# A change to a kernel

A Trainium2 kernel in Tile. Each change is traced through the code before it is run; then its result is given, and at the end why.

## The inputs

From the reference program:

~~~python
D_MODEL = 4096
BATCH = 1
SEQ = 512
DEPTH = 1
N_MIXERS = 2
HEAD_DIM = 64
N_Q_HEADS = D_MODEL // HEAD_DIM
N_KV_HEADS = N_Q_HEADS // 8
GROUP = N_Q_HEADS // N_KV_HEADS
ATTN_INNER = N_Q_HEADS * HEAD_DIM
KV_DIM = N_KV_HEADS * HEAD_DIM
ATTN_IN_COLS = 2 * ATTN_INNER + 2 * KV_DIM
WINDOW = 128
BLOCK = 128
CONV_INNER = D_MODEL
CONV_WIDTH = 31
CONV_IN_COLS = 3 * CONV_INNER
N_ATTN_LAYERS = (DEPTH + N_MIXERS - 1) // N_MIXERS
N_CONV_LAYERS = DEPTH // N_MIXERS
EPS = 1e-5
kernel_name = "hybrid_swa_sink_conformer_conv"
_drawn_inputs = setup_inputs
def setup_inputs(seed: int = 0) -> dict:
    key = jax.random.key(seed)
    ks = jax.random.split(key, 18)
    nrm = jax.random.normal
    NA, NC = N_ATTN_LAYERS, N_CONV_LAYERS
    return {
        "x": nrm(ks[0], (BATCH, SEQ, D_MODEL), jnp.float32),
        "norm_g": 1.0 + 0.01 * nrm(ks[1], (DEPTH, D_MODEL), jnp.float32),
        "attn_w_in": nrm(ks[2], (NA, D_MODEL, ATTN_IN_COLS), jnp.float32) * D_MODEL ** -0.5,
        "attn_b_in": 0.01 * nrm(ks[3], (NA, ATTN_IN_COLS), jnp.float32),
        "attn_sinks": 0.5 * nrm(ks[4], (NA, N_Q_HEADS), jnp.float32),
        "attn_w_out": nrm(ks[5], (NA, ATTN_INNER, D_MODEL), jnp.float32) * ATTN_INNER ** -0.5,
        "attn_b_out": 0.01 * nrm(ks[6], (NA, D_MODEL), jnp.float32),
        "conv_w_in": nrm(ks[7], (NC, D_MODEL, CONV_IN_COLS), jnp.float32) * D_MODEL ** -0.5,
        "conv_b_in": 0.01 * nrm(ks[8], (NC, CONV_IN_COLS), jnp.float32),
        "conv_dw_w": nrm(ks[9], (NC, CONV_WIDTH, CONV_INNER), jnp.float32) * CONV_WIDTH ** -0.5,
        "conv_dw_b": 0.01 * nrm(ks[10], (NC, CONV_INNER), jnp.float32),
        "conv_ln_g": 1.0 + 0.01 * nrm(ks[11], (NC, CONV_INNER), jnp.float32),
        "conv_ln_b": 0.01 * nrm(ks[12], (NC, CONV_INNER), jnp.float32),
        "conv_w_out": nrm(ks[13], (NC, CONV_INNER, D_MODEL), jnp.float32) * CONV_INNER ** -0.5,
        "conv_b_out": 0.01 * nrm(ks[14], (NC, D_MODEL), jnp.float32),
        "final_g": 1.0 + 0.01 * nrm(ks[15], (D_MODEL,), jnp.float32),
    }
def setup_inputs(seed=0):
    import zlib
    import numpy as np
    out = dict(_drawn_inputs(seed))
    spreads = {}
    factors = {'norm_g': 8.0,
     'attn_b_in': 8.0,
     'attn_sinks': 64.0,
     'attn_b_out': 200.0,
     'final_g': 180.856}
    for name, (base, spread) in spreads.items():
        noise = np.random.default_rng([zlib.crc32(name.encode()), seed]).standard_normal(out[name].shape)
        drawn = base * np.exp(spread * noise) if base else spread * noise
        out[name] = __import__('jax').numpy.asarray(drawn.astype(out[name].dtype))
    for name, factor in factors.items():
        out[name] = (out[name] * factor).astype(out[name].dtype)
    return out
~~~

## The kernel

This version passes the check below.

~~~python
from contextlib import ExitStack
import concourse.bass as bass
import concourse.tile as tile
from concourse import mybir
from concourse.masks import make_identity
from concourse._compat import with_exitstack
F32 = mybir.dt.float32
F32R = mybir.dt.float32r
I32 = mybir.dt.int32
AF = mybir.ActivationFunctionType
ALU = mybir.AluOpType
AX = mybir.AxisListType
P = 128
D = 4096
S = 512
HD = 64
NH = 64
NG = 8
KT = D // P
NB = S // P
KC = 4
NC = KT // KC
TPG = 9
NT = NG * TPG
CW = 512
NCC = D // CW
EPS = 1e-5
SCALE = HD ** -0.5
BIG = -3.0e38
RAW = 5
WB = 4
@with_exitstack
def hybrid_block_kernel(
    ctx: ExitStack,
    tc: tile.TileContext,
    x: bass.AP,
    xT: bass.AP,
    norm_g: bass.AP,
    w_in: bass.AP,
    b_in: bass.AP,
    sinks: bass.AP,
    w_out: bass.AP,
    b_out: bass.AP,
    final_g: bass.AP,
    out: bass.AP,
):
    nc = tc.nc
    PS = bass.MemoryType.PSUM
    const = ctx.enter_context(tc.tile_pool(name="const", bufs=1))
    ps_m = ctx.enter_context(tc.tile_pool(name="ps_m", bufs=4, space=PS))
    wpool = ctx.enter_context(tc.tile_pool(name="wpool", bufs=1))
    xg = ctx.enter_context(tc.tile_pool(name="xg", bufs=1))
    small = ctx.enter_context(tc.tile_pool(name="small", bufs=1))
    dram = ctx.enter_context(tc.tile_pool(name="dram", bufs=1, space=bass.MemoryType.DRAM))
    ident = const.tile([P, P], F32, name="ident")
    make_identity(nc, ident)
    mask = const.tile([P, 2, P], F32, name="mask")
    nc.gpsimd.memset(mask, 1.0)
    nc.gpsimd.affine_select(
        out=mask, in_=mask, pattern=[[0, 2], [-1, P]], compare_op=ALU.is_ge,
        fill=0.0, base=0, channel_multiplier=1,
    )
    ones = const.tile([P, P], F32, name="ones")
    nc.vector.memset(ones, 1.0)
    gcol = const.tile([P, KT], F32, name="gcol")
    nc.gpsimd.dma_start(gcol, norm_g)
    bcol = const.tile([P, NT], F32, name="bcol")
    nc.gpsimd.dma_start(bcol, b_in)
    sink = const.tile([P, NH], F32, name="sink")
    nc.gpsimd.dma_start(sink, sinks.broadcast_to([P, NH]))
    nsink = const.tile([P, NH], F32, name="nsink")
    nc.vector.tensor_scalar_mul(nsink, sink, -1.0)
    rbc = const.tile([P, S], F32, name="rbc")
    def mm(*a, **k):
        tc.keep_in_program_order(nc.tensor.matmul(*a, **k))
    def tr(*a, **k):
        tc.keep_in_program_order(nc.tensor.transpose(*a, **k))
    clock = [0, 0]
    due = []
    def at(slot, fn):
        due.append((slot, len(due), fn))
    def tick():
        clock[0] += 1
        for item in sorted(d for d in due if d[0] <= clock[0]):
            due.remove(item)
            item[2]()
    gT = dram.tile([KT, P, S], F32, name="gT")
    def split(src, hi, lo):
        nc.scalar.copy(hi, src)
        nc.vector.tensor_tensor(lo, src, hi.bitcast(F32), op=ALU.subtract)
    def rsqrt(v, y, n):
        a = small.tile([P, n], F32, name="rs_a", tag="rs_a", bufs=2)
        nc.scalar.activation(a, v, AF.Sqrt)
        nc.vector.reciprocal(y, a)
        nc.vector.tensor_tensor(a, y, y, op=ALU.mult)
        nc.vector.tensor_tensor(a, a, v, op=ALU.mult)
        nc.vector.tensor_scalar(a, a, -0.5, 1.5, op0=ALU.mult, op1=ALU.add)
        nc.vector.tensor_tensor(y, y, a, op=ALU.mult)
    def load_w(src):
        raw = wpool.tile([P, CW], F32, name="raw", tag="raw", bufs=RAW)
        nc.sync.dma_start(raw, src)
        hi = wpool.tile([P, CW], F32R, name="whi", tag="whi", bufs=WB)
        lo = wpool.tile([P, CW], F32R, name="wlo", tag="wlo", bufs=WB)
        split(raw, hi, lo)
        return hi, lo
    HS = S // 2
    KG = 8
    gs = {}
    yacc = [None, None]
    def load_g(half, kc):
        gh = xg.tile([P, KG, HS], F32R, name=f"gh{half}_{kc}", tag="hi", bufs=8)
        gl = xg.tile([P, KG, HS], F32R, name=f"gl{half}_{kc}", tag="lo", bufs=8)
        gs[half, kc] = gh, gl
        for j in range(0, KG, 2):
            raw = wpool.tile([P, 2, HS], F32, name="graw", tag="raw", bufs=RAW)
            kt = kc * KG + j
            nc.sync.dma_start(
                raw, gT[kt:kt + 2, :, half * HS:(half + 1) * HS].rearrange("k p s -> p k s")
            )
            split(raw, gh[:, j:j + 2, :], gl[:, j:j + 2, :])
    def mm_out(half, cc):
        for tb in range(2):
            yacc[tb] = ps_m.tile([P, CW], F32, name="acc")
        for kt in range(KT):
            if kt == 18 and (half, cc) == (0, 0):
                load_g(0, 3)
            if kt == 8 and half == 0 and 2 <= cc < 6:
                load_g(1, cc - 2)
            wh, wl = load_w(w_out[cc, kt])
            for tb in range(2):
                ts = slice(tb * P, (tb + 1) * P)
                h, l = (t[:, kt % KG, ts] for t in gs[half, kt // KG])
                mm(yacc[tb], h, wh, start=(kt == 0), stop=False)
                mm(yacc[tb], h, wl, start=False, stop=False)
                mm(yacc[tb], l, wh, start=False, stop=(kt == KT - 1))
            if kt % 2:
                tick()
    with ExitStack() as ph:
        att = ph.enter_context(tc.tile_pool(name="att", bufs=1))
        ps_s = ph.enter_context(tc.tile_pool(name="ps_s", bufs=2, space=PS))
        ps_t = ph.enter_context(tc.tile_pool(name="ps_t", bufs=1, space=PS))
        ps_o = ph.enter_context(tc.tile_pool(name="ps_o", bufs=1, space=PS))
        xh = [None] * NC
        xl = [None] * NC
        def load_x(kc):
            xh[kc] = xg.tile([P, KC, S], F32R, name=f"xh{kc}", tag="hi", bufs=8)
            xl[kc] = xg.tile([P, KC, S], F32R, name=f"xl{kc}", tag="lo", bufs=8)
            for j in range(KC):
                kt = kc * KC + j
                raw = wpool.tile([P, S], F32, name="xraw", tag="raw", bufs=RAW)
                nc.sync.dma_start(raw, xT[kt])
                nc.scalar.activation(xh[kc][:, j, :], raw, AF.Copy, scale=gcol[:, kt:kt + 1])
                nc.vector.scalar_tensor_tensor(
                    xl[kc][:, j, :], raw, gcol[:, kt:kt + 1], xh[kc][:, j, :].bitcast(F32),
                    op0=ALU.mult, op1=ALU.subtract,
                )
        def mm_chunk(acc, t, kc):
            wh, wl = load_w(w_in[t, kc])
            for j in range(KC):
                h, l = wh[:, j * P:(j + 1) * P], wl[:, j * P:(j + 1) * P]
                xhj, xlj = xh[kc][:, j, :], xl[kc][:, j, :]
                mm(acc, h, xhj, start=(kc == 0 and j == 0), stop=False)
                mm(acc, h, xlj, start=False, stop=False)
                mm(acc, l, xhj, start=False, stop=(kc == NC - 1 and j == KC - 1))
        def scaled(acc, tag="tmp"):
            t = att.tile([P, S], F32, name=tag, tag=tag, bufs=2)
            nc.vector.tensor_tensor(t, acc, rbc, op=ALU.mult)
            return t
        def norm_row():
            W = 512
            ssq = small.tile([P, NB, D // W], F32, name="ssq")
            for b in range(NB):
                for c in range(D // W):
                    xr = att.tile([P, W], F32, name="xr", tag="tmp", bufs=2)
                    nc.gpsimd.dma_start(xr, x[b * P:(b + 1) * P, c * W:(c + 1) * W])
                    nc.scalar.activation(xr, xr, AF.Square, accum_out=ssq[:, b, c:c + 1])
            v = small.tile([P, NB], F32, name="v4")
            nc.vector.tensor_reduce(v, ssq, axis=AX.X, op=ALU.add)
            nc.vector.tensor_scalar(v, v, 1.0 / D, EPS, op0=ALU.mult, op1=ALU.add)
            r = small.tile([P, NB], F32, name="r4")
            rsqrt(v, r, NB)
            pr = ps_t.tile([P, S], F32, name="pr", tag="pt")
            for b in range(NB):
                rb = small.tile([P, P], F32, name="rb", tag="rb", bufs=2)
                nc.vector.tensor_scalar_mul(rb, ones, r[:, b:b + 1])
                mm(pr[:, b * P:(b + 1) * P], rb, ident, start=True, stop=True)
            nc.vector.tensor_copy(rbc, pr)
        def kv_tile(g, acc):
            t = g * TPG
            b = bcol[:, t:t + 1]
            tmp = scaled(acc)
            kh = att.tile([P, S], F32R, name="kh", tag="kh", bufs=1)
            kl = att.tile([P, S], F32R, name="kl", tag="kl", bufs=1)
            nc.scalar.activation(kh[0:HD], tmp[0:HD], AF.Identity, bias=b[0:HD])
            nc.vector.scalar_tensor_tensor(
                kl[0:HD], tmp[0:HD], b[0:HD], kh[0:HD].bitcast(F32), op0=ALU.add, op1=ALU.subtract
            )
            nc.scalar.copy(kh[HD:P], kh[0:HD].bitcast(F32))
            nc.vector.tensor_copy(kl[HD:P], kl[0:HD].bitcast(F32))
            vT = att.tile([P, S], F32, name="vT", tag="tmp", bufs=2)
            nc.scalar.activation(vT[HD:P], tmp[HD:P], AF.Identity, bias=b[HD:P])
            vv = att.tile([P, NB, 2, HD], F32R, name="vv", tag="vv", bufs=2)
            def values():
                pv = ps_t.tile([P, NB, HD], F32, name="pv", tag="pt")
                for n in range(NB):
                    tr(pv[:, n, :], vT[HD:P, n * P:(n + 1) * P], ident[HD:P, HD:P])
                nc.scalar.copy(vv[:, :, 0, :], pv)
                nc.vector.tensor_tensor(
                    vv[:, :, 1, :], pv, vv[:, :, 0, :].bitcast(F32), op=ALU.subtract
                )
            at(clock[0] + 2, values)
            return kh, kl, vv
        def q_tile(g, p, acc):
            t = g * TPG + 1 + 2 * p
            b = bcol[:, t:t + 1]
            tmp = scaled(acc)
            q2 = att.tile([P, 2, S], F32R, name="q2", tag="q2", bufs=2)
            lo, hi = slice(0, HD), slice(HD, P)
            for h, own, other in ((0, lo, hi), (1, hi, lo)):
                nc.scalar.activation(q2[own, h, :], tmp[own], AF.Identity, bias=b[own])
                nc.vector.scalar_tensor_tensor(
                    q2[other, h, :], tmp[own], b[own], q2[own, h, :].bitcast(F32),
                    op0=ALU.add, op1=ALU.subtract,
                )
            return q2
        def scores(g, p, n, q2, kh, kl):
            hh = g * NG + 2 * p
            ps = ps_s.tile([P, 2, 2, P], F32, name="ps")
            for h in range(2):
                qb = q2[:, h, n * P:(n + 1) * P]
                o = ps[:, h, :, :] if n else ps[:, h, 1, :]
                ks = slice((n - 1) * P, (n + 1) * P) if n else slice(0, P)
                mm(o, qb, kh[:, ks], start=True, stop=False)
                mm(o, qb, kl[:, ks], start=False, stop=True)
            sm = ps[:, :, 0, :]
            if n == 0:
                nc.vector.memset(sm, BIG)
            nc.vector.copy_predicated(sm, mask.bitcast(I32), ps[:, :, 1, :])
            nm = small.tile([P, 2], F32, name="nm", tag="nm", bufs=3)
            nc.vector.tensor_reduce(nm, sm, axis=AX.X, op=ALU.max, negate=True)
            nc.vector.scalar_tensor_tensor(
                nm, nm, SCALE, nsink[:, hh:hh + 2], op0=ALU.mult, op1=ALU.min
            )
            es = small.tile([P, 2], F32, name="es", tag="es", bufs=3)
            nc.vector.tensor_tensor(es, nm, sink[:, hh:hh + 2], op=ALU.add)
            pr = att.tile([P, 2, P], F32, name="prob", tag="prob", bufs=3)
            den = small.tile([P, 2], F32, name="den", tag="den", bufs=3)
            for h in range(2):
                nc.scalar.activation(
                    pr[:, h, :], ps[:, h, 0, :], AF.Exp, bias=nm[:, h:h + 1], scale=SCALE,
                    accum_out=den[:, h:h + 1],
                )
            nc.scalar.activation(es, es, AF.Exp)
            nc.vector.tensor_tensor(den, den, es, op=ALU.add)
            nc.vector.reciprocal(den, den)
            for h in range(2):
                nc.vector.tensor_scalar_mul(pr[:, h, :], pr[:, h, :], den[:, h:h + 1])
            return pr
        def turn(n, pr):
            pt = ps_t.tile([P, 2, P], F32, name="pt", tag="pt")
            for h in range(2):
                tr(pt[:, h, :], pr[:, h, :], ident)
            ph_ = att.tile([P, 2, P], F32R, name="ph", tag="ph", bufs=2)
            pl_ = att.tile([P, 2, P], F32, name="pl", tag="pl", bufs=2)
            nc.scalar.copy(ph_, pt)
            nc.vector.tensor_tensor(pl_, pt, ph_.bitcast(F32), op=ALU.subtract)
            parts = []
            for cur in ((True, False) if n else (True,)):
                for src in (ph_.bitcast(F32), pl_):
                    w = att.tile([P, 2, P], F32R, name="pw", tag="pw", bufs=8)
                    nc.gpsimd.affine_select(
                        out=w, in_=src, fill=0.0,
                        pattern=[[0, 2], [1 if cur else -1, P]],
                        compare_op=ALU.is_ge if cur else ALU.is_gt,
                        base=0, channel_multiplier=-1 if cur else 1,
                    )
                    parts.append((n if cur else n - 1, w))
            return parts
        def attend(po, parts, vv):
            for i, (blk, w) in enumerate(parts):
                mm(po, vv[:, blk, :, :], w, start=(i == 0), stop=(i == len(parts) - 1))
        LAG, STEP = 2, 3
        def pair(g, p, q2, kh, kl, vv, then):
            o = att.tile([P, S], F32, name="o", tag="o", bufs=2)
            lo, hi = slice(0, HD), slice(HD, P)
            po = [None]
            def first(n):
                pr = scores(g, p, n, q2, kh, kl)
                at(clock[0] + LAG, lambda: second(n, pr))
            def second(n, pr):
                parts = turn(n, pr)
                at(clock[0] + LAG, lambda: third(n, parts))
            def third(n, parts):
                if n % 2 == 0:
                    po[0] = ps_o.tile([P, 2, 2, P], F32, name="po")
                attend(po[0][:, n % 2], parts, vv)
                if n % 2 == 0:
                    return
                ov = o.rearrange("p (m n q) -> p m n q", m=NB // 2, q=P)[:, n // 2]
                for h, own, other in ((0, lo, hi), (1, hi, lo)):
                    ot = att.tile([P, 2, P], F32, name="ot", tag="ot", bufs=2)
                    nc.scalar.copy(ot[own], po[0][other, :, h, :])
                    nc.vector.tensor_tensor(ov[own], po[0][own, :, h, :], ot[own], op=ALU.add)
                if n == NB - 1:
                    then(o)
            for n in range(NB):
                clock[1] = max(clock[1] + STEP, clock[0] + LAG)
                at(clock[1], lambda n=n: first(n))
        def gate(g, p, acc):
            t = g * TPG + 2 + 2 * p
            z = scaled(acc, "z")
            nc.scalar.activation(z, z, AF.Silu, bias=bcol[:, t:t + 1])
            return z
        def finish(g, p, o, z):
            nc.vector.tensor_tensor(o, o, z, op=ALU.mult)
            nc.gpsimd.dma_start(gT[g * 4 + p], o)
        class Group:
            pass
        def evacuate(t, acc):
            g, i = divmod(t, TPG)
            if i == 0:
                st.kv = kv_tile(g, acc)
                return
            p = (i - 1) // 2
            have = st.have.setdefault(t - (i - 1) % 2, {})
            def both(**k):
                have.update(k)
                if len(have) == 2:
                    finish(g, p, have["o"], have["z"])
            if i % 2:
                pair(g, p, q_tile(g, p, acc), *st.kv, lambda o: both(o=o))
            else:
                both(z=gate(g, p, acc))
        st = Group()
        st.have = {}
        NPRE = 4
        accs = [ps_m.tile([P, S], F32, name="acc") for _ in range(NPRE)]
        for kc in range(NC):
            load_x(kc)
            for t in range(NPRE):
                mm_chunk(accs[t], t, kc)
        norm_row()
        for t in range(NPRE):
            evacuate(t, accs[t])
        for t in range(NPRE, NT):
            acc = ps_m.tile([P, S], F32, name="acc")
            for kc in range(NC):
                mm_chunk(acc, t, kc)
                if t == NT - 1 and 0 < kc < 4:
                    load_g(0, kc - 1)
                tick()
            evacuate(t, acc)
        mm_out(0, 0)
        while due:
            tick()
    outp = ctx.enter_context(tc.tile_pool(name="outp", bufs=1))
    for half in range(2):
        ys = [outp.tile([P, D], F32, name=f"y{tb}", tag="y", bufs=2) for tb in range(2)]
        ssq = [small.tile([P, NCC], F32, name=f"sq{tb}", tag="sq", bufs=4) for tb in range(2)]
        for cc in range(NCC):
            cs = slice(cc * CW, (cc + 1) * CW)
            bo = outp.tile([P, CW], F32, name="bo", tag="bo", bufs=2)
            nc.gpsimd.dma_start(bo, b_out[:, cs].broadcast_to([P, CW]))
            fg = outp.tile([P, CW], F32, name="fg", tag="fg", bufs=2)
            nc.gpsimd.dma_start(fg, final_g[:, cs].broadcast_to([P, CW]))
            xbs = []
            for tb in range(2):
                r0 = half * HS + tb * P
                xb = outp.tile([P, CW], F32, name="xb", tag="xb", bufs=3)
                nc.gpsimd.dma_start(xb, x[r0:r0 + P, cs])
                nc.gpsimd.tensor_tensor(xb, xb, bo, op=ALU.add)
                xbs.append(xb)
            if (half, cc) != (0, 0):
                mm_out(half, cc)
            for tb in range(2):
                y = ys[tb][:, cs]
                nc.vector.tensor_tensor(xbs[tb], yacc[tb], xbs[tb], op=ALU.add)
                nc.vector.tensor_tensor(y, xbs[tb], fg, op=ALU.mult)
                nc.scalar.activation(
                    xbs[tb], xbs[tb], AF.Square, accum_out=ssq[tb][:, cc:cc + 1]
                )
        for tb in range(2):
            r0 = half * HS + tb * P
            v = small.tile([P, 1], F32, name="v1", tag="v1", bufs=2)
            nc.vector.tensor_reduce(v, ssq[tb], axis=AX.X, op=ALU.add)
            nc.vector.tensor_scalar(v, v, 1.0 / D, EPS, op0=ALU.mult, op1=ALU.add)
            r = small.tile([P, 1], F32, name="r1", tag="r1", bufs=2)
            rsqrt(v, r, 1)
            for c in range(4):
                cs = slice(c * (D // 4), (c + 1) * (D // 4))
                if c % 2:
                    nc.scalar.mul(ys[tb][:, cs], ys[tb][:, cs], r)
                else:
                    nc.vector.tensor_scalar_mul(ys[tb][:, cs], ys[tb][:, cs], r)
                nc.sync.dma_start(out[r0:r0 + P, cs], ys[tb][:, cs])
def _columns():
    cols = []
    for g in range(NG):
        cols += range(D + g * HD, D + (g + 1) * HD)
        cols += range(D + NG * HD + g * HD, D + NG * HD + (g + 1) * HD)
        for p in range(4):
            c = g * 512 + p * P
            cols += range(c, c + P)
            cols += range(D + 2 * NG * HD + c, D + 2 * NG * HD + c + P)
    return cols
def kernel(x, norm_g, attn_w_in, attn_b_in, attn_sinks, attn_w_out, attn_b_out, final_g, **_):
    import numpy as np
    import concourse.bacc as bacc
    from concourse.bass_utils import run_bass_kernel_spmd
    cols = _columns()
    x2 = np.ascontiguousarray(x[0])
    w = np.asarray(attn_w_in)[0][:, cols]
    arrays = {
        "x": x2,
        "xT": np.ascontiguousarray(x2.T).reshape(KT, P, S),
        "norm_g": np.ascontiguousarray(np.asarray(norm_g)[0].reshape(KT, P).T),
        "w_in": np.ascontiguousarray(
            w.reshape(NC, KC, P, NT, P).transpose(3, 0, 2, 1, 4)
        ).reshape(NT, NC, P, KC * P),
        "b_in": np.ascontiguousarray(np.asarray(attn_b_in)[0][cols].reshape(NT, P).T),
        "sinks": np.ascontiguousarray(np.asarray(attn_sinks)[0])[None],
        "w_out": np.ascontiguousarray(
            np.asarray(attn_w_out)[0].reshape(KT, P, NCC, CW).transpose(2, 0, 1, 3)
        ),
        "b_out": np.ascontiguousarray(np.asarray(attn_b_out)[0])[None],
        "final_g": np.ascontiguousarray(final_g)[None],
    }
    nc = bacc.Bacc("TRN2", target_bir_lowering=False, num_devices=1)
    args = [
        nc.dram_tensor(f"in_{k}", a.shape, mybir.dt.from_np(a.dtype), kind="ExternalInput").ap()
        for k, a in arrays.items()
    ]
    y = nc.dram_tensor("out_y", (S, D), F32, kind="ExternalOutput").ap()
    with tile.TileContext(nc, schedule_with_timeline_sim=True) as tc:
        hybrid_block_kernel(tc, *args, y)
    r = run_bass_kernel_spmd(nc, [{f"in_{k}": a for k, a in arrays.items()}], core_ids=[0])
    return r.results[0]["out_y"].reshape(1, S, D)
~~~

## The check

Each version is built for the chip and then run in the instruction-level simulator with its race detector on. The run must end, and the outputs must be finite and agree with the reference within bounds. A version can fail by a data race, a semaphore race, a deadlock, NaN or inf, wrong values, a read of memory that it has not written, or a refusal by the build. The simulator fills memory that was never written with NaN and refuses most reads of bytes that still belong to an earlier tile. Tile gives a tile its slot at its first write; tiles of one tag take their slots in the order in which the code first writes them, while other ready work may be reordered; a deadlock over slots is found when the kernel is built.

## Change 1, to the kernel above

~~~diff
--- before.py
+++ after.py
@@ -22,13 +22,16 @@
 NC = KT // KC
 TPG = 9
 NT = NG * TPG
+QH = P // 2
+TILES = ("kv", "q0", "q1", "z0", "q2", "z1", "q3", "z2", "z3")
 CW = 512
 NCC = D // CW
 EPS = 1e-5
 SCALE = HD ** -0.5
 BIG = -3.0e38
-RAW = 5
+RAW = 6
 WB = 4
+HOLD = 16
 @with_exitstack
 def hybrid_block_kernel(
     ctx: ExitStack,
@@ -54,22 +57,30 @@
     dram = ctx.enter_context(tc.tile_pool(name="dram", bufs=1, space=bass.MemoryType.DRAM))
     ident = const.tile([P, P], F32, name="ident")
     make_identity(nc, ident)
-    mask = const.tile([P, 2, P], F32, name="mask")
+    mask = const.tile([P, 2, QH], F32, name="mask")
     nc.gpsimd.memset(mask, 1.0)
-    nc.gpsimd.affine_select(
-        out=mask, in_=mask, pattern=[[0, 2], [-1, P]], compare_op=ALU.is_ge,
-        fill=0.0, base=0, channel_multiplier=1,
-    )
+    for h in range(2):
+        rows = mask[h * QH:(h + 1) * QH]
+        nc.gpsimd.affine_select(
+            out=rows, in_=rows, pattern=[[0, 2], [-1, QH]], compare_op=ALU.is_ge,
+            fill=0.0, base=0, channel_multiplier=1,
+        )
     ones = const.tile([P, P], F32, name="ones")
-    nc.vector.memset(ones, 1.0)
+    nc.vector.memset(ones, 0.0)
+    nc.scalar.activation(ones, ones, AF.Exp)
     gcol = const.tile([P, KT], F32, name="gcol")
-    nc.gpsimd.dma_start(gcol, norm_g)
+    nc.sync.dma_start(gcol, norm_g)
     bcol = const.tile([P, NT], F32, name="bcol")
     nc.gpsimd.dma_start(bcol, b_in)
-    sink = const.tile([P, NH], F32, name="sink")
-    nc.gpsimd.dma_start(sink, sinks.broadcast_to([P, NH]))
-    nsink = const.tile([P, NH], F32, name="nsink")
+    sink = const.tile([P, NH // 2], F32, name="sink")
+    for h in range(2):
+        nc.gpsimd.dma_start(
+            sink[h * QH:(h + 1) * QH], sinks[h:h + 1].broadcast_to([QH, NH // 2])
+        )
+    nsink = const.tile([P, NH // 2], F32, name="nsink")
     nc.vector.tensor_scalar_mul(nsink, sink, -1.0)
+    nbcol = const.tile([P, NT], F32, name="nbcol")
+    nc.vector.tensor_scalar_mul(nbcol, bcol, -1.0)
     rbc = const.tile([P, S], F32, name="rbc")
     def mm(*a, **k):
         tc.keep_in_program_order(nc.tensor.matmul(*a, **k))
@@ -106,35 +117,35 @@
     HS = S // 2
     KG = 8
     gs = {}
-    yacc = [None, None]
-    def load_g(half, kc):
-        gh = xg.tile([P, KG, HS], F32R, name=f"gh{half}_{kc}", tag="hi", bufs=8)
-        gl = xg.tile([P, KG, HS], F32R, name=f"gl{half}_{kc}", tag="lo", bufs=8)
-        gs[half, kc] = gh, gl
-        for j in range(0, KG, 2):
-            raw = wpool.tile([P, 2, HS], F32, name="graw", tag="raw", bufs=RAW)
-            kt = kc * KG + j
-            nc.sync.dma_start(
-                raw, gT[kt:kt + 2, :, half * HS:(half + 1) * HS].rearrange("k p s -> p k s")
+    def load_g(half, i):
+        kc, j = divmod(2 * i, KG)
+        if j == 0:
+            gs[half, kc] = (
+                xg.tile([P, KG, HS], F32R, name=f"gh{half}_{kc}", tag="hi", bufs=8),
+                xg.tile([P, KG, HS], F32R, name=f"gl{half}_{kc}", tag="lo", bufs=8),
             )
-            split(raw, gh[:, j:j + 2, :], gl[:, j:j + 2, :])
-    def mm_out(half, cc):
-        for tb in range(2):
-            yacc[tb] = ps_m.tile([P, CW], F32, name="acc")
+        gh, gl = gs[half, kc]
+        raw = wpool.tile([P, 2, HS], F32, name="graw", tag="raw", bufs=RAW)
+        kt = 2 * i
+        nc.sync.dma_start(
+            raw, gT[kt:kt + 2, :, half * HS:(half + 1) * HS].rearrange("k p s -> p k s")
+        )
+        split(raw, gh[:, j:j + 2, :], gl[:, j:j + 2, :])
+    def mm_out(half, cc, beside=None):
+        acc = [ps_m.tile([P, CW], F32, name="acc") for _ in range(2)]
         for kt in range(KT):
-            if kt == 18 and (half, cc) == (0, 0):
-                load_g(0, 3)
-            if kt == 8 and half == 0 and 2 <= cc < 6:
-                load_g(1, cc - 2)
+            for fn in (beside or {}).get(kt, ()):
+                fn()
             wh, wl = load_w(w_out[cc, kt])
             for tb in range(2):
-                ts = slice(tb * P, (tb + 1) * P)
-                h, l = (t[:, kt % KG, ts] for t in gs[half, kt // KG])
-                mm(yacc[tb], h, wh, start=(kt == 0), stop=False)
-                mm(yacc[tb], h, wl, start=False, stop=False)
-                mm(yacc[tb], l, wh, start=False, stop=(kt == KT - 1))
-            if kt % 2:
-                tick()
+                mm_block(acc[tb], half, kt, tb, wh, wl)
+        return acc
+    def mm_block(acc, half, kt, tb, wh, wl):
+        ts = slice(tb * P, (tb + 1) * P)
+        h, l = (t[:, kt % KG, ts] for t in gs[half, kt // KG])
+        mm(acc, h, wh, start=(kt == 0), stop=False)
+        mm(acc, h, wl, start=False, stop=False)
+        mm(acc, l, wh, start=False, stop=(kt == KT - 1))
     with ExitStack() as ph:
         att = ph.enter_context(tc.tile_pool(name="att", bufs=1))
         ps_s = ph.enter_context(tc.tile_pool(name="ps_s", bufs=2, space=PS))
@@ -166,14 +177,13 @@
             t = att.tile([P, S], F32, name=tag, tag=tag, bufs=2)
             nc.vector.tensor_tensor(t, acc, rbc, op=ALU.mult)
             return t
+        ssq = small.tile([P, NB, NC], F32, name="ssq")
+        def squares(b, c):
+            W = D // NC
+            xr = att.tile([P, W], F32, name="xr", tag="tmp", bufs=2)
+            nc.gpsimd.dma_start(xr, x[b * P:(b + 1) * P, c * W:(c + 1) * W])
+            nc.scalar.activation(xr, xr, AF.Square, accum_out=ssq[:, b, c:c + 1])
         def norm_row():
-            W = 512
-            ssq = small.tile([P, NB, D // W], F32, name="ssq")
-            for b in range(NB):
-                for c in range(D // W):
-                    xr = att.tile([P, W], F32, name="xr", tag="tmp", bufs=2)
-                    nc.gpsimd.dma_start(xr, x[b * P:(b + 1) * P, c * W:(c + 1) * W])
-                    nc.scalar.activation(xr, xr, AF.Square, accum_out=ssq[:, b, c:c + 1])
             v = small.tile([P, NB], F32, name="v4")
             nc.vector.tensor_reduce(v, ssq, axis=AX.X, op=ALU.add)
             nc.vector.tensor_scalar(v, v, 1.0 / D, EPS, op0=ALU.mult, op1=ALU.add)
@@ -185,6 +195,7 @@
                 nc.vector.tensor_scalar_mul(rb, ones, r[:, b:b + 1])
                 mm(pr[:, b * P:(b + 1) * P], rb, ident, start=True, stop=True)
             nc.vector.tensor_copy(rbc, pr)
+        NW = S // QH + 1
         def kv_tile(g, acc):
             t = g * TPG
             b = bcol[:, t:t + 1]
@@ -197,21 +208,27 @@
             )
             nc.scalar.copy(kh[HD:P], kh[0:HD].bitcast(F32))
             nc.vector.tensor_copy(kl[HD:P], kl[0:HD].bitcast(F32))
-            vT = att.tile([P, S], F32, name="vT", tag="tmp", bufs=2)
-            nc.scalar.activation(vT[HD:P], tmp[HD:P], AF.Identity, bias=b[HD:P])
-            vv = att.tile([P, NB, 2, HD], F32R, name="vv", tag="vv", bufs=2)
-            def values():
-                pv = ps_t.tile([P, NB, HD], F32, name="pv", tag="pt")
-                for n in range(NB):
-                    tr(pv[:, n, :], vT[HD:P, n * P:(n + 1) * P], ident[HD:P, HD:P])
-                nc.scalar.copy(vv[:, :, 0, :], pv)
-                nc.vector.tensor_tensor(
-                    vv[:, :, 1, :], pv, vv[:, :, 0, :].bitcast(F32), op=ALU.subtract
-                )
-            at(clock[0] + 2, values)
-            return kh, kl, vv
+            vT = att.tile([P, QH + S + QH], F32, name="vT", tag="vT", bufs=1)
+            nc.gpsimd.memset(vT[HD:P, 0:QH], 0.0)
+            nc.gpsimd.memset(vT[HD:P, QH + S:], 0.0)
+            nc.scalar.activation(vT[HD:P, QH:QH + S], tmp[HD:P], AF.Identity, bias=b[HD:P])
+            vv = att.tile([P, NW, 2, HD], F32R, name="vv", tag="vv", bufs=1)
+            vw = att.tile([P, NW - 1, 2, HD], F32R, name="vw", tag="vw", bufs=1)
+            def values(m0, m1):
+                pv = ps_t.tile([P, m1 - m0, HD], F32, name="pv", tag="pt")
+                for m in range(m0, m1):
+                    tr(pv[:, m - m0, :], vT[HD:P, m * QH:m * QH + P], ident[HD:P, HD:P])
+                hi, lo = (vv[:, m0:m1, i, :] for i in range(2))
+                nc.scalar.copy(hi, pv)
+                nc.vector.tensor_tensor(lo, pv, hi.bitcast(F32), op=ALU.subtract)
+            def twice():
+                nc.gpsimd.tensor_copy(vw[0:QH], vv[0:QH, 1:].bitcast(F32))
+                nc.gpsimd.tensor_copy(vw[QH:P], vv[QH:P, :NW - 1].bitcast(F32))
+            at(clock[0] + 1, lambda: values(0, 5))
+            at(clock[0] + 2, lambda: (values(5, NW), twice()))
+            return kh, kl, vv, vw
         def q_tile(g, p, acc):
-            t = g * TPG + 1 + 2 * p
+            t = g * TPG + TILES.index(f"q{p}")
             b = bcol[:, t:t + 1]
             tmp = scaled(acc)
             q2 = att.tile([P, 2, S], F32R, name="q2", tag="q2", bufs=2)
@@ -224,63 +241,72 @@
                 )
             return q2
         def scores(g, p, n, q2, kh, kl):
-            hh = g * NG + 2 * p
-            ps = ps_s.tile([P, 2, 2, P], F32, name="ps")
-            for h in range(2):
-                qb = q2[:, h, n * P:(n + 1) * P]
-                o = ps[:, h, :, :] if n else ps[:, h, 1, :]
-                ks = slice((n - 1) * P, (n + 1) * P) if n else slice(0, P)
-                mm(o, qb, kh[:, ks], start=True, stop=False)
-                mm(o, qb, kl[:, ks], start=False, stop=True)
-            sm = ps[:, :, 0, :]
+            hh = slice(g * 4 + p, g * 4 + p + 1)
+            ps = ps_s.tile([P, 2, QH + P], F32, name="ps")
+            for u in range(2):
+                t0 = n * P + u * QH
+                k0 = max(t0 - P, 0)
+                o = ps[:, u, k0 - (t0 - P):]
+                qb = q2[:, :, t0:t0 + QH]
+                mm(o, qb, kh[:, k0:t0 + QH], start=True, stop=False)
+                mm(o, qb, kl[:, k0:t0 + QH], start=False, stop=True)
             if n == 0:
-                nc.vector.memset(sm, BIG)
-            nc.vector.copy_predicated(sm, mask.bitcast(I32), ps[:, :, 1, :])
+                for u in range(2):
+                    nc.vector.memset(ps[:, u, 0:P - u * QH], BIG)
+            nc.vector.copy_predicated(ps[:, :, 0:QH], mask.bitcast(I32), ps[:, :, P:])
             nm = small.tile([P, 2], F32, name="nm", tag="nm", bufs=3)
-            nc.vector.tensor_reduce(nm, sm, axis=AX.X, op=ALU.max, negate=True)
-            nc.vector.scalar_tensor_tensor(
-                nm, nm, SCALE, nsink[:, hh:hh + 2], op0=ALU.mult, op1=ALU.min
+            nc.vector.tensor_reduce(nm, ps[:, :, 0:P], axis=AX.X, op=ALU.max, negate=True)
+            nc.vector.tensor_scalar(
+                nm, nm, SCALE, nsink[:, hh], op0=ALU.mult, op1=ALU.min
             )
             es = small.tile([P, 2], F32, name="es", tag="es", bufs=3)
-            nc.vector.tensor_tensor(es, nm, sink[:, hh:hh + 2], op=ALU.add)
             pr = att.tile([P, 2, P], F32, name="prob", tag="prob", bufs=3)
             den = small.tile([P, 2], F32, name="den", tag="den", bufs=3)
-            for h in range(2):
+            for u in range(2):
                 nc.scalar.activation(
-                    pr[:, h, :], ps[:, h, 0, :], AF.Exp, bias=nm[:, h:h + 1], scale=SCALE,
-                    accum_out=den[:, h:h + 1],
+                    pr[:, u, :], ps[:, u, 0:P], AF.Exp, bias=nm[:, u:u + 1], scale=SCALE,
+                    accum_out=den[:, u:u + 1],
                 )
-            nc.scalar.activation(es, es, AF.Exp)
+            nc.scalar.activation(es, nm, AF.Exp, bias=sink[:, hh])
             nc.vector.tensor_tensor(den, den, es, op=ALU.add)
             nc.vector.reciprocal(den, den)
-            for h in range(2):
-                nc.vector.tensor_scalar_mul(pr[:, h, :], pr[:, h, :], den[:, h:h + 1])
+            for u in range(2):
+                nc.vector.tensor_scalar_mul(pr[:, u, :], pr[:, u, :], den[:, u:u + 1])
             return pr
         def turn(n, pr):
             pt = ps_t.tile([P, 2, P], F32, name="pt", tag="pt")
-            for h in range(2):
-                tr(pt[:, h, :], pr[:, h, :], ident)
-            ph_ = att.tile([P, 2, P], F32R, name="ph", tag="ph", bufs=2)
-            pl_ = att.tile([P, 2, P], F32, name="pl", tag="pl", bufs=2)
-            nc.scalar.copy(ph_, pt)
-            nc.vector.tensor_tensor(pl_, pt, ph_.bitcast(F32), op=ALU.subtract)
-            parts = []
-            for cur in ((True, False) if n else (True,)):
-                for src in (ph_.bitcast(F32), pl_):
-                    w = att.tile([P, 2, P], F32R, name="pw", tag="pw", bufs=8)
-                    nc.gpsimd.affine_select(
-                        out=w, in_=src, fill=0.0,
-                        pattern=[[0, 2], [1 if cur else -1, P]],
-                        compare_op=ALU.is_ge if cur else ALU.is_gt,
-                        base=0, channel_multiplier=-1 if cur else 1,
-                    )
-                    parts.append((n if cur else n - 1, w))
-            return parts
-        def attend(po, parts, vv):
-            for i, (blk, w) in enumerate(parts):
-                mm(po, vv[:, blk, :, :], w, start=(i == 0), stop=(i == len(parts) - 1))
+            for u in range(2):
+                tr(pt[:, u, :], pr[:, u, :], ident)
+            wh = att.tile([P, 2, P], F32R, name="wh", tag="wh", bufs=2)
+            wl = att.tile([P, 2, P], F32R, name="wl", tag="wl", bufs=2)
+            ww = att.tile([P, 2, P], F32R, name="ww", tag="ww", bufs=2)
+            lo, hi = slice(0, QH), slice(QH, P)
+            nc.scalar.copy(wh, pt)
+            nc.vector.tensor_tensor(wl, pt, wh.bitcast(F32), op=ALU.subtract)
+            def keep(out, src, own):
+                nc.gpsimd.affine_select(
+                    out=out, in_=src.bitcast(F32), fill=0.0,
+                    pattern=[[0, 4], [1 if own else -1, QH]],
+                    compare_op=ALU.is_ge if own else ALU.is_gt,
+                    base=0, channel_multiplier=-1 if own else 1,
+                )
+            keep(ww[lo], wh[lo], True)
+            keep(ww[hi], wl[lo], True)
+            if n:
+                keep(wh[lo], wh[lo], False)
+                keep(wl[lo], wl[lo], False)
+            return wh, wl, ww
+        def attend(po, n, parts, vv, vw):
+            wh, wl, ww = parts
+            for u in range(2):
+                m = 2 * n + u
+                o = po[:, u]
+                if m:
+                    mm(o, vv[:, m - 1, :, :], wh[:, u], start=True, stop=False)
+                    mm(o, vv[:, m - 1, :, :], wl[:, u], start=False, stop=False)
+                mm(o, vw[:, m, :, :], ww[:, u], start=(m == 0), stop=True)
         LAG, STEP = 2, 3
-        def pair(g, p, q2, kh, kl, vv, then):
+        def pair(g, p, q2, kh, kl, vv, vw, then):
             o = att.tile([P, S], F32, name="o", tag="o", bufs=2)
             lo, hi = slice(0, HD), slice(HD, P)
             po = [None]
@@ -293,73 +319,101 @@
             def third(n, parts):
                 if n % 2 == 0:
                     po[0] = ps_o.tile([P, 2, 2, P], F32, name="po")
-                attend(po[0][:, n % 2], parts, vv)
+                attend(po[0][:, n % 2], n, parts, vv, vw)
                 if n % 2 == 0:
                     return
-                ov = o.rearrange("p (m n q) -> p m n q", m=NB // 2, q=P)[:, n // 2]
+                ov = o.rearrange("p (m u q) -> p m u q", m=NB // 2, q=QH)[:, n // 2]
+                pq = po[0].rearrange("p n u (h q) -> p (n u) h q", h=2)
                 for h, own, other in ((0, lo, hi), (1, hi, lo)):
-                    ot = att.tile([P, 2, P], F32, name="ot", tag="ot", bufs=2)
-                    nc.scalar.copy(ot[own], po[0][other, :, h, :])
-                    nc.vector.tensor_tensor(ov[own], po[0][own, :, h, :], ot[own], op=ALU.add)
+                    ot = att.tile([P, 4, QH], F32, name="ot", tag="ot", bufs=2)
+                    nc.scalar.copy(ot[own], pq[other, :, h, :])
+                    nc.vector.tensor_tensor(ov[own], pq[own, :, h, :], ot[own], op=ALU.add)
                 if n == NB - 1:
                     then(o)
             for n in range(NB):
                 clock[1] = max(clock[1] + STEP, clock[0] + LAG)
                 at(clock[1], lambda n=n: first(n))
         def gate(g, p, acc):
-            t = g * TPG + 2 + 2 * p
+            t = g * TPG + TILES.index(f"z{p}")
             z = scaled(acc, "z")
-            nc.scalar.activation(z, z, AF.Silu, bias=bcol[:, t:t + 1])
+            e = att.tile([P, S], F32, name="e", tag="tmp", bufs=2)
+            nc.scalar.activation(e, z, AF.Exp, scale=-1.0, bias=nbcol[:, t:t + 1])
+            nc.gpsimd.tensor_scalar_add(z, z, bcol[:, t:t + 1])
+            nc.vector.tensor_scalar_add(e, e, 1.0)
+            nc.vector.reciprocal(e, e)
+            nc.gpsimd.tensor_tensor(z, z, e, op=ALU.mult)
             return z
         def finish(g, p, o, z):
             nc.vector.tensor_tensor(o, o, z, op=ALU.mult)
             nc.gpsimd.dma_start(gT[g * 4 + p], o)
-        class Group:
-            pass
+        kv = [None]
+        have = {}
+        def both(g, p, **k):
+            got = have.setdefault((g, p), {})
+            got.update(k)
+            if len(got) == 2:
+                finish(g, p, got["o"], got["z"])
         def evacuate(t, acc):
             g, i = divmod(t, TPG)
-            if i == 0:
-                st.kv = kv_tile(g, acc)
+            if TILES[i] == "kv":
+                kv[0] = kv_tile(g, acc)
                 return
-            p = (i - 1) // 2
-            have = st.have.setdefault(t - (i - 1) % 2, {})
-            def both(**k):
-                have.update(k)
-                if len(have) == 2:
-                    finish(g, p, have["o"], have["z"])
-            if i % 2:
-                pair(g, p, q_tile(g, p, acc), *st.kv, lambda o: both(o=o))
+            p = int(TILES[i][1])
+            if TILES[i][0] == "q":
+                pair(g, p, q_tile(g, p, acc), *kv[0], lambda o: both(g, p, o=o))
             else:
-                both(z=gate(g, p, acc))
-        st = Group()
-        st.have = {}
+                both(g, p, z=gate(g, p, acc))
         NPRE = 4
         accs = [ps_m.tile([P, S], F32, name="acc") for _ in range(NPRE)]
+        rows = [(b, c) for b in range(NB) for c in range(NC)]
         for kc in range(NC):
             load_x(kc)
+            if kc == NC - 1:
+                norm_row()
             for t in range(NPRE):
                 mm_chunk(accs[t], t, kc)
-        norm_row()
-        for t in range(NPRE):
-            evacuate(t, accs[t])
+                if kc == NC - 1:
+                    evacuate(t, accs[t])
+                elif kc:
+                    for _ in range(2):
+                        if rows:
+                            squares(*rows.pop(0))
         for t in range(NPRE, NT):
             acc = ps_m.tile([P, S], F32, name="acc")
             for kc in range(NC):
                 mm_chunk(acc, t, kc)
-                if t == NT - 1 and 0 < kc < 4:
-                    load_g(0, kc - 1)
+                if t == NT - 1 and kc:
+                    load_g(0, 2 * kc - 2)
+                    load_g(0, 2 * kc - 1)
                 tick()
             evacuate(t, acc)
-        mm_out(0, 0)
         while due:
             tick()
     outp = ctx.enter_context(tc.tile_pool(name="outp", bufs=1))
+    def scale_out(half, tb, y, sq, pieces):
+        r0 = half * HS + tb * P
+        r = small.tile([P, 1], F32, name="r1", tag="r1", bufs=2)
+        def root():
+            v = small.tile([P, 1], F32, name="v1", tag="v1", bufs=2)
+            nc.vector.tensor_reduce(v, sq, axis=AX.X, op=ALU.add)
+            nc.vector.tensor_scalar(v, v, 1.0 / D, EPS, op0=ALU.mult, op1=ALU.add)
+            rsqrt(v, r, 1)
+        def piece(i):
+            w = D // pieces
+            c = slice(i * w, (i + 1) * w)
+            if i % 3 == 1:
+                nc.scalar.mul(y[:, c], y[:, c], r)
+            else:
+                nc.vector.tensor_scalar_mul(y[:, c], y[:, c], r)
+            nc.sync.dma_start(out[r0:r0 + P, c], y[:, c])
+        return [root] + [lambda i=i: piece(i) for i in range(pieces)]
+    later = []
     for half in range(2):
         ys = [outp.tile([P, D], F32, name=f"y{tb}", tag="y", bufs=2) for tb in range(2)]
-        ssq = [small.tile([P, NCC], F32, name=f"sq{tb}", tag="sq", bufs=4) for tb in range(2)]
-        for cc in range(NCC):
+        sq = [small.tile([P, NCC], F32, name=f"sq{tb}", tag="sq", bufs=4) for tb in range(2)]
+        def bring(cc):
             cs = slice(cc * CW, (cc + 1) * CW)
-            bo = outp.tile([P, CW], F32, name="bo", tag="bo", bufs=2)
+            bo = outp.tile([P, CW], F32, name="bo", tag="bo", bufs=1)
             nc.gpsimd.dma_start(bo, b_out[:, cs].broadcast_to([P, CW]))
             fg = outp.tile([P, CW], F32, name="fg", tag="fg", bufs=2)
             nc.gpsimd.dma_start(fg, final_g[:, cs].broadcast_to([P, CW]))
@@ -370,38 +424,68 @@
                 nc.gpsimd.dma_start(xb, x[r0:r0 + P, cs])
                 nc.gpsimd.tensor_tensor(xb, xb, bo, op=ALU.add)
                 xbs.append(xb)
-            if (half, cc) != (0, 0):
-                mm_out(half, cc)
+            return fg, xbs
+        def land(tb, cc, acc, fg, xb):
+            y = ys[tb][:, cc * CW:(cc + 1) * CW]
+            nc.vector.tensor_tensor(xb, acc, xb, op=ALU.add)
+            nc.scalar.activation(y, xb, AF.Square, accum_out=sq[tb][:, cc:cc + 1])
+            nc.vector.tensor_tensor(y, xb, fg, op=ALU.mult)
+        last = half == 1
+        for cc in range(NCC - last):
+            fg, xbs = bring(cc)
+            beside = {}
+            if half == 0 and cc == 0:
+                beside = {4: [lambda: load_g(0, 14)], 14: [lambda: load_g(0, 15)]}
+            elif half == 0:
+                for j, kt in enumerate((3, 13, 23)):
+                    i = 3 * (cc - 1) + j
+                    if i < KT // 2:
+                        beside[kt] = [lambda i=i: load_g(1, i)]
+            elif cc == 0:
+                beside = {1 + 3 * i: [fn] for i, fn in enumerate(later)}
+            elif cc == NCC - 2:
+                held = {}
+                def hold(kt):
+                    i, j = divmod(kt - HOLD, 4)
+                    if j == 0:
+                        held[i] = (
+                            xg.tile([P, 4, CW], F32R, name=f"wh{i}", tag="hi", bufs=8),
+                            xg.tile([P, 4, CW], F32R, name=f"wl{i}", tag="lo", bufs=8),
+                        )
+                    raw = wpool.tile([P, CW], F32, name="raw", tag="raw", bufs=RAW)
+                    nc.sync.dma_start(raw, w_out[NCC - 1, kt])
+                    split(raw, *(w[:, j, :] for w in held[i]))
+                beside = {2 * i: [lambda kt=HOLD + i: hold(kt)] for i in range(KT - HOLD)}
+            acc = mm_out(half, cc, beside)
             for tb in range(2):
-                y = ys[tb][:, cs]
-                nc.vector.tensor_tensor(xbs[tb], yacc[tb], xbs[tb], op=ALU.add)
-                nc.vector.tensor_tensor(y, xbs[tb], fg, op=ALU.mult)
-                nc.scalar.activation(
-                    xbs[tb], xbs[tb], AF.Square, accum_out=ssq[tb][:, cc:cc + 1]
-                )
+                land(tb, cc, acc[tb], fg, xbs[tb])
+        if not last:
+            for tb in range(2):
+                fns = scale_out(half, tb, ys[tb], sq[tb], 4)
+                later += fns
+            continue
+        fg, xbs = bring(NCC - 1)
+        acc = [ps_m.tile([P, CW], F32, name="acc") for _ in range(2)]
+        for kt in range(HOLD):
+            wh, wl = load_w(w_out[NCC - 1, kt])
+            for tb in range(2):
+                mm_block(acc[tb], half, kt, tb, wh, wl)
         for tb in range(2):
-            r0 = half * HS + tb * P
-            v = small.tile([P, 1], F32, name="v1", tag="v1", bufs=2)
-            nc.vector.tensor_reduce(v, ssq[tb], axis=AX.X, op=ALU.add)
-            nc.vector.tensor_scalar(v, v, 1.0 / D, EPS, op0=ALU.mult, op1=ALU.add)
-            r = small.tile([P, 1], F32, name="r1", tag="r1", bufs=2)
-            rsqrt(v, r, 1)
-            for c in range(4):
-                cs = slice(c * (D // 4), (c + 1) * (D // 4))
-                if c % 2:
-                    nc.scalar.mul(ys[tb][:, cs], ys[tb][:, cs], r)
-                else:
-                    nc.vector.tensor_scalar_mul(ys[tb][:, cs], ys[tb][:, cs], r)
-                nc.sync.dma_start(out[r0:r0 + P, cs], ys[tb][:, cs])
+            for kt in range(HOLD, KT):
+                i, j = divmod(kt - HOLD, 4)
+                wh, wl = (w[:, j, :] for w in held[i])
+                mm_block(acc[tb], half, kt, tb, wh, wl)
+            land(tb, NCC - 1, acc[tb], fg, xbs[tb])
+            for fn in scale_out(half, tb, ys[tb], sq[tb], 8):
+                fn()
 def _columns():
     cols = []
     for g in range(NG):
         cols += range(D + g * HD, D + (g + 1) * HD)
         cols += range(D + NG * HD + g * HD, D + NG * HD + (g + 1) * HD)
-        for p in range(4):
-            c = g * 512 + p * P
+        for name in TILES[1:]:
+            c = g * 512 + int(name[1]) * P + (D + 2 * NG * HD if name[0] == "z" else 0)
             cols += range(c, c + P)
-            cols += range(D + 2 * NG * HD + c, D + 2 * NG * HD + c + P)
     return cols
 def kernel(x, norm_g, attn_w_in, attn_b_in, attn_sinks, attn_w_out, attn_b_out, final_g, **_):
     import numpy as np
@@ -418,7 +502,7 @@
             w.reshape(NC, KC, P, NT, P).transpose(3, 0, 2, 1, 4)
         ).reshape(NT, NC, P, KC * P),
         "b_in": np.ascontiguousarray(np.asarray(attn_b_in)[0][cols].reshape(NT, P).T),
-        "sinks": np.ascontiguousarray(np.asarray(attn_sinks)[0])[None],
+        "sinks": np.ascontiguousarray(np.asarray(attn_sinks)[0].reshape(NH // 2, 2).T),
         "w_out": np.ascontiguousarray(
             np.asarray(attn_w_out)[0].reshape(KT, P, NCC, CW).transpose(2, 0, 1, 3)
         ),
~~~

### Trace

1. Hunks in order.
- Constants: `QH = 64`, `TILES`, `RAW` 5→6, `HOLD = 16`.
- Mask becomes [128,2,64] per half; `ones` comes from Exp(0); `sink` and `nsink` become [128,32]; `nbcol` is new.
- `load_g` is split per pair of kt; `mm_out` loses its ticks and gains `beside`.
- `squares` is spread out and uses tag `tmp`.
- `kv_tile`: padded `vT` (bufs 1), `vv` of 9 windows (bufs 2→1), new `vw` (bufs 1), `values` at +1 and +2.
- `scores`, `turn` and `attend` use 64-query blocks; tags `wh`/`wl`/`ww` have bufs 2.
- `gate` uses Exp; tile order changes; `norm_row` moves before the last chunk; `held` weights and `later` are added in the output phase.

2. Is the score geometry right? `ps` is 2·192·4 = 1536 B, one bank. For n=0,u=0: `k0=0`, offset 128, 64 keys. For n=0,u=1: t0=64, offset 64, 128 keys. For n=3,u=1: t0=448, k0=320, 192 keys. Each start/stop pair closes before the next `start=True` clears the bank's bits. `memset(ps[:, u, 0:P - u * QH], BIG)` fills exactly the uncovered columns. Slot s<64 takes the current key when q≥s, else key t0-128+s, which is the 128-wide window. The geometry holds, provided `affine_select` counts channels from the slice start, which the printed lines do not show.

3. Sinks: the host's `reshape(NH // 2, 2).T` gives [2,32], so row h, column g*4+p is head g*8+2p+h. `nm <= -sink` keeps the argument of `es` at or below 0. Each scalar operand is [128,1].

4. Values: window m covers keys 64(m-1)..64(m+1)-1; the last reads `vT` columns 512:640, and the width is 640. `vw[0:QH, m]` is window m+1's low half and `vw[QH:P, m]` is window m's high half, both keys 64m... For m=1 the unmasked low half of `wh` meets the zero pad of window 0. For m=0 only `ww` is used. Every byte read is written.

5. Gate: preactivations have a spread near 8, so the largest exp(-z) is near exp(42), finite. `z*1/(1+e)` is Silu. No NaN source appears. `_columns` and `evacuate` both follow `TILES`.

6. `ssq`: 7·4·2 = 56 calls are available for kc=1..6? That range gives 6 trips × 4 × 2 = 48, while 32 rows are needed. All are issued before `norm_row`. W=512 and c<8 match `ssq`. `pr` uses `ps_t`, not a fifth `ps_m` bank.

7. Can single-buffered `vv` survive a group change? Clock arithmetic is needed. The prefix evacuates tiles 0..3 at clock 0 without ticks. `clock[1] = max(clock[1] + STEP, clock[0] + LAG)` gives q0 scores at 3,6,9,12 and q1 at 15,18,21,24. q2 is tile 4, evacuated at clock 8: 27,30,33,36. q3 is tile 6, evacuated at clock 24: 39,42,45,48. Tile 9 is group 1's kv; tiles 4..9 make 6·8 = 48 ticks, so `kv_tile(1)` is traced at clock 48.

8. Is `kh` safe? The last `first(3)` runs in tick 48, before `evacuate(9)`. Its reads of the old `kh` are already traced and depend on nothing of group 1. `kh` closes.

9. Is `vv` safe? For q3, n=3: `first` at 48, `second` at 50, `third` at 52. `third` reads group 0's `vv[:, m - 1]` for m=6,7, and `vw[:, 6..7]`. The new `values(0, 5)` is due at 49 and `(values(5, NW), twice())` at 50. So the new `vv` is first written in the code before the old one's last read.
- `nc.scalar.copy(hi, pv)` at 49 needs the only `vv` slot, so it waits for `third(3)`.
- `third(3)` needs `wh`, `wl`, `ww` from `turn(3)` at 50.
- `turn(3)` writes `pt`, tag "pt" in `ps_t`, `bufs=1`. That slot holds the `pv` of tick 49, which is freed only after the scalar copy and the subtract into `vv`.
The cycle is copy → third(3) → turn(3) → slot "pt" → copy.

10. Can reordering escape? `pv` comes earlier than `pt` in the tag, and both are filled by `tr`, kept in program order. Nothing lets `turn(3)` go first: tick 49 precedes tick 50. The removed `vv` `bufs=2` would have let the copy proceed; the same 48/50/52 timing existed before, but with `values` at +2, traced behind `turn(3)`. Later groups are 72 ticks apart: q3 is evacuated at +48 and its last `third` is at +63, so only the first boundary closes the cycle, but one is enough.

11. Does the due list tie and compare lambdas? At tick 47 `third(2)` enters as (49,1); at 48 `second(3)` enters as (50,1); `values` enter as (49,2) and (50,3). No tie at this boundary.

12. Space in bytes per partition. Const: 512·3+128+288+128·2+288+2048 = 4544. `wpool`: (6+8)·2048 = 28672. `xg`: 16·8192 = 131072. `att`: tmp 4096, kh/kl 4096, vT 2560, vv 4608, vw 4096, q2 8192, prob 3072, wh/wl/ww 6144, o 4096, ot 2048, z 4096 = 47104. `small`, rounded to 32 B: 128+64+1024+288+128+128+64 = 1824. The sum is 213216 against 208 KiB = 212992, while unrounded `small` (1432) gives 212824. The Trainium skill (SBUF — State Buffer) gives the usable size only as about 208 KiB, so a space refusal is possible but undecided.

13. Output phase: `held` tiles [128,4,512] are 8192 B, the same as the g tiles, with four per tag. Half 0's g tiles are idle by then. `load_g(1, i)` reaches i=15 at cc=6, before half 1. `later` has 10 functions at kt 1..28, all run in half 1's cc=0; the first `land` writes that need the new `y` slots come after them. This closes.

14. Weighing: scores, values, gate and output phase read correctly. The space total lies within a few hundred bytes of an approximate limit. The `vv`/"pt" cycle at the first group boundary exists on every schedule and should be found when the slots are assigned. The forecast is a deadlock, with a space refusal as the runner-up.

Verdict before the run: it deadlocks (chance of passing: 6 in 100).

### Result

The version was refused by the build.

~~~text
AssertionError: matmul: the stationary operand (lhsT) lowers to [[1024, 128], [512, 2], [1, 64]], which must be a [K, M] pattern with exactly one free dimension (got 3 dims including the partition dim); slice or rearrange lhsT so its free dims merge (the compiler back end: "RHS AP can only have one free dimension")
  line 335, in <lambda>: at(clock[1], lambda n=n: first(n))
  line 314, in first: pr = scores(g, p, n, q2, kh, kl)
  line 251, in scores: mm(o, qb, kh[:, k0:t0 + QH], start=True, stop=False)
  line 86, in mm: tc.keep_in_program_order(nc.tensor.matmul(*a, **k))
~~~

## Trying a fix

The message names `scores`: the stationary operand is [[1024, 128], [512, 2], [1, 64]]. The change's `qb = q2[:, :, t0:t0 + QH]` takes 64 queries from each of two heads that lie `S` = 512 apart in `q2` [P, 2, S], so two free dims cannot merge; before it, one head gave one run of 128. A repair can put both heads' 64 queries side by side. Storing `q2` as [P, 8, 2, QH] does so at equal size; `vv[:, m - 1, :, :]` already has that form, and no other stationary operand has the slip. Two hidden faults are mended too. Step 9's cycle holds: `values` at 49 precedes the last `third` at 52, so `values` moves to 53 and 54. Step 12's rounded total, 213216, exceeds 212992; one `rb` buffer fewer gives 212704.

~~~diff
--- before.py
+++ after.py
@@ -192,5 +192,5 @@
             pr = ps_t.tile([P, S], F32, name="pr", tag="pt")
             for b in range(NB):
-                rb = small.tile([P, P], F32, name="rb", tag="rb", bufs=2)
+                rb = small.tile([P, P], F32, name="rb", tag="rb", bufs=1)
                 nc.vector.tensor_scalar_mul(rb, ones, r[:, b:b + 1])
                 mm(pr[:, b * P:(b + 1) * P], rb, ident, start=True, stop=True)
@@ -225,6 +225,6 @@
                 nc.gpsimd.tensor_copy(vw[0:QH], vv[0:QH, 1:].bitcast(F32))
                 nc.gpsimd.tensor_copy(vw[QH:P], vv[QH:P, :NW - 1].bitcast(F32))
-            at(clock[0] + 1, lambda: values(0, 5))
-            at(clock[0] + 2, lambda: (values(5, NW), twice()))
+            at(clock[0] + 5, lambda: values(0, 5))
+            at(clock[0] + 6, lambda: (values(5, NW), twice()))
             return kh, kl, vv, vw
         def q_tile(g, p, acc):
@@ -232,10 +232,11 @@
             b = bcol[:, t:t + 1]
             tmp = scaled(acc)
-            q2 = att.tile([P, 2, S], F32R, name="q2", tag="q2", bufs=2)
+            tq = tmp.rearrange("p (m q) -> p m q", q=QH)
+            q2 = att.tile([P, S // QH, 2, QH], F32R, name="q2", tag="q2", bufs=2)
             lo, hi = slice(0, HD), slice(HD, P)
             for h, own, other in ((0, lo, hi), (1, hi, lo)):
-                nc.scalar.activation(q2[own, h, :], tmp[own], AF.Identity, bias=b[own])
+                nc.scalar.activation(q2[own, :, h, :], tq[own], AF.Identity, bias=b[own])
                 nc.vector.scalar_tensor_tensor(
-                    q2[other, h, :], tmp[own], b[own], q2[own, h, :].bitcast(F32),
+                    q2[other, :, h, :], tq[own], b[own], q2[own, :, h, :].bitcast(F32),
                     op0=ALU.add, op1=ALU.subtract,
                 )
@@ -248,5 +249,5 @@
                 k0 = max(t0 - P, 0)
                 o = ps[:, u, k0 - (t0 - P):]
-                qb = q2[:, :, t0:t0 + QH]
+                qb = q2[:, 2 * n + u, :, :]
                 mm(o, qb, kh[:, k0:t0 + QH], start=True, stop=False)
                 mm(o, qb, kl[:, k0:t0 + QH], start=False, stop=True)
~~~

Each stationary slice is now one run of 128 elements. Group 0 has `values` at 5 and 6, before its first `third` at 7; group 1 has them at 53 and 54, after the old `vv` is last read at 52. No due entries tie there. Remaining risks are the space limit itself, `affine_select` with a [4, 64] pattern on a [2, 128] tile and counting channels from the slice start, and numerical agreement. Together they leave a moderate chance. Chance of passing: 57 in 100.

The patched version passed the check.

The pass bears out the new layout of `q2`; the patched version was not run on a chip. That layout cures the fault and keeps the change. No run tested the two other hunks alone: "Two hidden faults" is more than was shown, since step 12 leaves space undecided. They give up the early `values` and the overlap of a second `rb`. Two `vv` buffers would add 4608 bytes instead.

## Why change 1 failed

The rule comes from the message: without a `perf_mode` such as DoubleRow, a stationary operand must lower to a [K, M] pattern with exactly one free dimension. Two free dimensions with counts above 1, like the two here, merge only where the outer step equals the inner count times the inner step. Before change 1, `q2[:, h, n * P:(n + 1) * P]` was contiguous within one head, so the question never arose. In the patched layout column h·64+q still means head h, query q, so the score rows keep their meaning.

On a chip. The build refuses this version, so no program exists and nothing reaches a chip.

The trace in hindsight. Step 2 went wrong. It worked out the output columns, the key range and the mask, but never the pattern of the operand in `qb = q2[:, :, t0:t0 + QH]`, and so called the geometry sound. Step 14 repeated this when it said that the scores read correctly, and its forecast of a deadlock therefore named a failure that the build did not reach. The other changed stationary operands, such as `vv[:, m - 1, :, :]`, merge to 128.

Step 6 first names 56 calls, then 48; 48 is right, since the last chunk takes the other branch.

The cycle of steps 9 and 10 was not reached: the assertion stopped the build first. Its clock numbers recount correctly, so it is likely a second fault. The patched version lacks it: group 1's `values` fall at 53 and 54, after group 0's last `third` at 52, and still before group 1's own first `third` at 62.

The pass also bears out step 2's proviso that `affine_select` counts channels from the slice start. The space question of step 12 stays open for the unpatched `rb`.

To carry over. When a change packs several heads or blocks into one matmul's stationary operand, lower that slice to steps and counts from the tile's shape, and check that its free dimensions merge into one.
